# A change to a kernel

A Trainium2 kernel in Tile for eight cores. Each change is traced through the code before it is run; then its result is given, and at the end why.

## The reference

~~~python
import math
import jax, jax.numpy as jnp
from jax import lax
import numpy as np
D_MODEL = 2048
BATCH = 1
SEQ = 512
DEPTH = 1
SGU_WIDTH = D_MODEL // 2
SGU_CHUNK = 128
SGU_GROUPS = 8
SGU_GROUP_DIM = SGU_WIDTH // SGU_GROUPS
HY_WIDTH = D_MODEL // 2
HY_ORDER = 2
HY_SHORT = 3
HY_EMB = 33
HY_BANDS = (HY_EMB - 1) // 2
HY_FILTER_HIDDEN = 64
HY_DIRS = 2
HY_DECAY_TARGET = 1e-2
HY_FAST_DECAY = 0.3
HY_SLOW_DECAY = 1.5
HY_FILTER_INIT_SCALE = 0.05
N_BRANCHES = 2
D_FF = 4 * D_MODEL
IN_WIDTH = 2 * SGU_WIDTH + (HY_ORDER + 1) * HY_WIDTH + N_BRANCHES * D_MODEL
N_MOD = 6
DEEPNORM_ALPHA = (2.0 * DEPTH) ** 0.25
DEEPNORM_BETA = (8.0 * DEPTH) ** -0.25
LN_EPS = 1e-5
kernel_name = "hybrid_gmlp_hyena_deepnorm_adaln_block"
def layer_norm(x, g, b):
    xf = x.astype(jnp.float32)
    mu = jnp.mean(xf, axis=-1, keepdims=True)
    var = jnp.mean(jnp.square(xf - mu), axis=-1, keepdims=True)
    y = (xf - mu) * lax.rsqrt(var + LN_EPS) * g.astype(jnp.float32) + b.astype(jnp.float32)
    return y.astype(x.dtype)
def spatial_gating(u, v, ln_g, ln_b, w_s, b_s):
    bsz, s, _ = v.shape
    n_chunks = s // SGU_CHUNK
    vn = layer_norm(v, ln_g, ln_b).reshape(bsz, n_chunks, SGU_CHUNK, SGU_GROUPS, SGU_GROUP_DIM)
    mixed = jnp.einsum('gqp,bnpgc->bnqgc', w_s, vn) + b_s.T[None, None, :, :, None]
    return u * mixed.reshape(bsz, s, SGU_WIDTH)
def short_conv(z, w, b):
    s = z.shape[1]
    pad = HY_SHORT // 2
    zp = jnp.pad(z, ((0, 0), (pad, HY_SHORT - 1 - pad), (0, 0)))
    return sum(w[j] * zp[:, j:j + s] for j in range(HY_SHORT)) + b
def hyena_filters(L, w1, b1, w2, b2, freq, w3):
    f32 = jnp.float32
    t = jnp.linspace(0.0, 1.0, L, dtype=f32)[:, None]
    omega = 2.0 * math.pi * jnp.arange(L, dtype=f32)[:, None] / L
    bands = jnp.linspace(1e-4, HY_BANDS - 1, HY_BANDS, dtype=f32)[None, :]
    feats = jnp.concatenate([t, jnp.cos(bands * omega), -jnp.sin(bands * omega)], axis=-1)
    fr = freq.astype(f32)
    h = jnp.sin(fr * (feats @ w1.astype(f32) + b1.astype(f32)))
    h = jnp.sin(fr * (h @ w2.astype(f32) + b2.astype(f32)))
    h = h @ w3.astype(f32)
    min_decay = math.log(HY_DECAY_TARGET) / HY_SLOW_DECAY
    max_decay = math.log(HY_DECAY_TARGET) / HY_FAST_DECAY
    deltas = jnp.abs(jnp.linspace(min_decay, max_decay, HY_WIDTH, dtype=f32))
    window = jnp.exp(-t * deltas)
    return h.reshape(L, HY_DIRS, HY_ORDER, HY_WIDTH) * window[:, None, None, :]
def two_sided_spectrum(h_fwd, h_bwd):
    L, ch = h_fwd.shape
    k = jnp.concatenate([h_fwd.at[0].add(h_bwd[0]), jnp.zeros((1, ch), h_fwd.dtype), h_bwd[:0:-1]], axis=0)
    return jnp.fft.rfft(k, axis=0)
def fft_long_conv(u, k_spec, skip):
    L = u.shape[1]
    uf = u.astype(jnp.float32)
    y = jnp.fft.irfft(jnp.fft.rfft(uf, n=2 * L, axis=1) * k_spec[None], n=2 * L, axis=1)[:, :L]
    return (y + uf * skip.astype(jnp.float32)).astype(u.dtype)
def hyena(z, conv_w, conv_b, w1, b1, w2, b2, freq, w3, skip):
    z = short_conv(z, conv_w, conv_b)
    v, x1, x2 = jnp.split(z, HY_ORDER + 1, axis=-1)
    filt = hyena_filters(z.shape[1], w1, b1, w2, b2, freq, w3)
    y = v
    for n, gate in enumerate((x1, x2)):
        k_spec = two_sided_spectrum(filt[:, 0, n], filt[:, 1, n])
        y = gate * fft_long_conv(y, k_spec, skip[n])
    return y
def setup_float32(seed: int = 0) -> dict:
    key = jax.random.key(0)
    keys = iter(jax.random.split(key, 40))
    D = D_MODEL
    L = DEPTH
    def nrm(shape, scale):
        return jax.random.normal(next(keys), shape, jnp.float32) * scale
    return {
        "x": nrm((BATCH, SEQ, D), 1.0),
        "c": nrm((BATCH, D), 1.0),
        "w_ada": nrm((L, D, N_MOD * D), 0.5 * D ** -0.5),
        "b_ada": nrm((L, N_MOD * D), 0.02),
        "w_in": nrm((L, D, IN_WIDTH), D ** -0.5),
        "b_in": nrm((L, IN_WIDTH), 0.02),
        "sgu_ln_g": 1.0 + nrm((L, SGU_WIDTH), 0.05),
        "sgu_ln_b": nrm((L, SGU_WIDTH), 0.02),
        "sgu_w": nrm((L, SGU_GROUPS, SGU_CHUNK, SGU_CHUNK), SGU_CHUNK ** -0.5),
        "sgu_b": 1.0 + nrm((L, SGU_GROUPS, SGU_CHUNK), 0.1),
        "hy_conv_w": nrm((L, HY_SHORT, (HY_ORDER + 1) * HY_WIDTH), HY_SHORT ** -0.5),
        "hy_conv_b": nrm((L, (HY_ORDER + 1) * HY_WIDTH), 0.02),
        "hy_w1": nrm((L, HY_EMB, HY_FILTER_HIDDEN), HY_EMB ** -0.5),
        "hy_b1": nrm((L, HY_FILTER_HIDDEN), 0.1),
        "hy_w2": nrm((L, HY_FILTER_HIDDEN, HY_FILTER_HIDDEN), HY_FILTER_HIDDEN ** -0.5),
        "hy_b2": nrm((L, HY_FILTER_HIDDEN), 0.1),
        "hy_freq": 1.0 + nrm((L, HY_FILTER_HIDDEN), 0.1),
        "hy_w3": nrm((L, HY_FILTER_HIDDEN, HY_DIRS * HY_ORDER * HY_WIDTH), HY_FILTER_INIT_SCALE * HY_FILTER_HIDDEN ** -0.5),
        "hy_skip": nrm((L, HY_ORDER, HY_WIDTH), 0.5),
        "w_branch_a": nrm((L, SGU_WIDTH, D), DEEPNORM_BETA * SGU_WIDTH ** -0.5),
        "w_branch_b": nrm((L, HY_WIDTH, D), DEEPNORM_BETA * HY_WIDTH ** -0.5),
        "w_o": nrm((L, D, D), DEEPNORM_BETA * D ** -0.5),
        "b_o": nrm((L, D), 0.02),
        "ln1_g": 1.0 + nrm((L, D), 0.05),
        "ln1_b": nrm((L, D), 0.02),
        "w_m1": nrm((L, D, D_FF), DEEPNORM_BETA * D ** -0.5),
        "b_m1": nrm((L, D_FF), 0.02),
        "w_m2": nrm((L, D_FF, D), DEEPNORM_BETA * D_FF ** -0.5),
        "b_m2": nrm((L, D), 0.02),
        "ln2_g": 1.0 + nrm((L, D), 0.05),
        "ln2_b": nrm((L, D), 0.02),
    }
def reference_float32(x, c, w_ada, b_ada, w_in, b_in, sgu_ln_g, sgu_ln_b, sgu_w, sgu_b,
              hy_conv_w, hy_conv_b, hy_w1, hy_b1, hy_w2, hy_b2, hy_freq, hy_w3, hy_skip,
              w_branch_a, w_branch_b, w_o, b_o, ln1_g, ln1_b,
              w_m1, b_m1, w_m2, b_m2, ln2_g, ln2_b):
    split_pts = [SGU_WIDTH, 2 * SGU_WIDTH, 2 * SGU_WIDTH + (HY_ORDER + 1) * HY_WIDTH]
    cond = jax.nn.silu(c)
    for l in range(DEPTH):
        mod = (cond @ w_ada[l] + b_ada[l])[:, None, :]
        sh1, sc1, g1, sh2, sc2, g2 = jnp.split(mod, N_MOD, axis=-1)
        h = x * (1.0 + sc1) + sh1
        z = h @ w_in[l] + b_in[l]
        z_u, z_v, z_h, z_g = jnp.split(z, split_pts, axis=-1)
        y_a = spatial_gating(jax.nn.gelu(z_u, approximate=False), jax.nn.gelu(z_v, approximate=False),
                             sgu_ln_g[l], sgu_ln_b[l], sgu_w[l], sgu_b[l]) @ w_branch_a[l]
        y_b = hyena(z_h, hy_conv_w[l], hy_conv_b[l], hy_w1[l], hy_b1[l], hy_w2[l], hy_b2[l],
                    hy_freq[l], hy_w3[l], hy_skip[l]) @ w_branch_b[l]
        gate_a, gate_b = jnp.split(jax.nn.sigmoid(z_g), N_BRANCHES, axis=-1)
        mix = (gate_a * y_a + gate_b * y_b) @ w_o[l] + b_o[l]
        x = layer_norm(DEEPNORM_ALPHA * x + g1 * mix, ln1_g[l], ln1_b[l])
        h = x * (1.0 + sc2) + sh2
        f = jnp.square(jax.nn.relu(h @ w_m1[l] + b_m1[l])) @ w_m2[l] + b_m2[l]
        x = layer_norm(DEEPNORM_ALPHA * x + g2 * f, ln2_g[l], ln2_b[l])
    return x
_drawn_inputs = setup_float32
def setup_float32(seed=0):
    import zlib
    import numpy as np
    out = dict(_drawn_inputs(seed))
    spreads = {}
    factors = {'b_ada': 7.731,
     'b_in': 8.0,
     'sgu_ln_g': 64.0,
     'sgu_ln_b': 200.0,
     'sgu_b': 64.0,
     'hy_conv_w': 2.674,
     'hy_conv_b': 8.0,
     'hy_w1': 4.505,
     'hy_b1': 8.0,
     'hy_w2': 3.888,
     'hy_b2': 8.0,
     'hy_freq': 8.0,
     'hy_w3': 3.717,
     'hy_skip': 2.926,
     'b_o': 45.618,
     'ln1_b': 2.839,
     'b_m1': 8.0,
     'b_m2': 8.0,
     'ln2_b': 2.772}
    for name, (base, spread) in spreads.items():
        noise = np.random.default_rng([zlib.crc32(name.encode()), seed]).standard_normal(out[name].shape)
        drawn = base * np.exp(spread * noise) if base else spread * noise
        out[name] = __import__('jax').numpy.asarray(drawn.astype(out[name].dtype))
    for name, factor in factors.items():
        out[name] = (out[name] * factor).astype(out[name].dtype)
    return out
def setup_inputs():
    return {k: jnp.asarray(v).astype(jnp.bfloat16) for k, v in setup_float32(0).items()}
def reference(**inputs):
    out = reference_float32(**{k: v.astype(jnp.float32) for k, v in inputs.items()})
    return jax.tree.map(lambda v: v.astype(jnp.bfloat16), out)
~~~

## The kernel

This version passes the check below. Parts that the changes do not touch are left out, as marked.

~~~python
import math
from contextlib import contextmanager
import ml_dtypes
import numpy as np
import concourse.bass as bass
import concourse.tile as tile
from concourse import mybir
BF = mybir.dt.bfloat16
F32 = mybir.dt.float32
ACT = mybir.ActivationFunctionType
ALU = mybir.AluOpType
AX = mybir.AxisListType
GROUPS = [list(range(8))]
AXES = ("core_a", "core_b", "hbm")
L = 512
ALPHA = 2.0 ** 0.25
EPS = 1e-5
MAGIC = 1.5 * 2.0 ** 23
def input_shard_spec():
    return {
        "x": (None, AXES, None),
        "c": (None, AXES),
# ... lines 23 to 39 left out
def _split3(a):
    a = a.astype(np.float32)
    hi = a.astype(ml_dtypes.bfloat16)
    r = a - hi.astype(np.float32)
    mid = r.astype(ml_dtypes.bfloat16)
    lo = (r - mid.astype(np.float32)).astype(ml_dtypes.bfloat16)
    return hi, mid, lo
def _tiles(m):
    return np.ascontiguousarray(m.reshape(-1, 128, m.shape[1]).transpose(1, 0, 2))
# ... lines 49 to 75 left out
def kernel(tc, ins, outs):
    nc = tc.nc
    class Ordered:
        def __init__(self, eng, names):
            self.eng, self.names = eng, names
        def __getattr__(self, n):
            f = getattr(self.eng, n)
            if n not in self.names:
                return f
            return lambda *a, **k: tc.keep_in_program_order(f(*a, **k))
# ... lines 86 to 90 left out
    K = {n: nc.inline_tensor(a, name="const_" + n) for n, a in _constants().items()}
    I = {n: a for n, a in ins.items()}
    out = outs[0]
    dma = Ordered(nc.sync, ("dma_start",)).dma_start
    with tc.sbuf_pool(name="sb", bufs=1) as sb, tc.psum_pool(name="ps", bufs=1) as pp:
        def T(shape, dt=F32, name=None, tag=None):
            return sb.tile(list(shape), dt, name=name, tag=tag or name)
        def acc(name):
            return pp.tile([128, 512], F32, name=name, tag="acc", bufs=3)
        def ch(name):
            return pp.tile([128, 512], F32, name=name, tag="ch", bufs=3)
        turn = [0]
        def any_acc(name):
            turn[0] += 1
            return (acc, ch)[turn[0] % 2](name)
        def sm(name, shape=(128, 512), dt=F32):
            return pp.tile(list(shape), dt, name=name, tag="sm", bufs=2)
        def pinned(ins):
            seen = nc.cur_bb.bb.instructions
            at = next(i for i in range(len(seen) - 1, -1, -1) if seen[i] is ins)
            prev = next((i for i in reversed(seen[:at]) if i.engine == ins.engine), None)
            if prev is not None:
                tc.add_manual_dep(ins, prev.name, mybir.DependencyInfo(mybir.DependencyClass.NoSync, mybir.DependencyReason.DATA),
                                  reason="program order")
        @contextmanager
        def block(outs_, n, name):
            with tc.collective(replica_groups=GROUPS, shared_outs=outs_, sems=n, stream=name) as cc:
                for sig in cc.barrier_signals:
                    pinned(sig)
                yield cc
        def send(cc, i, dst, src, sync, pat, form="repeat"):
            inc = cc.remote_dma_broadcast_einops(dst, src, remote_sem=cc.sems[i], **{form: pat})
            pinned(cc.last_trigger.ins)
            cc.wait_inc(cc.sems[i], inc, acquire=[sync])
        def xchg(dst, src, pat, name):
            with block([dst], 1, name) as cc:
                send(cc, 0, dst, src, cc.shared_outs[0], pat)
# ... lines 128 to 132 left out
        def load_wada1(i):
            dma(out=wada1[:, :, i * 1024:(i + 1) * 1024], in_=wav[:, :, i * 1024:(i + 1) * 1024])
# ... lines 135 to 138 left out
        dma(out=xt[:, 0:1024], in_=I["x"][0][:, 0:1024])
# ... lines 140 to 161 left out
        KS = [2 * r + j for j in range(2) for r in range(8)]
        def load_win(k):
            dma(out=win[:, k], in_=w5[k * 128:(k + 1) * 128, :, bass.ds(pid * 128, 128)])
        load_win(0)
        dma(out=xt[:, 1024:2048], in_=I["x"][0][:, 1024:2048])
        w3 = T([64, 4, 128], BF, "w3", tag="a1")
        wind = T([128, 4, 128], BF, "wind", tag="a2")
        skr = T([1, 2, 128], BF, "skr")
        ct = T([128, 16384], BF, "ct")
        xall = rt[:, 8192:16384].rearrange("p (j r f) -> p j r f", r=8, j=2)
        xk = rt[:, 8192:16384].rearrange("p (j r k t) -> p j k r t", r=8, j=2, k=8)
        def xf(k):
            return ct[:, k * 512:(k + 1) * 512]
        wo = ct[:, 8192:12288].rearrange("p (k c) -> p k c", c=256)
        gt = ct[:, 12288:14336].rearrange("p (n a c) -> p n a c", n=4, c=128)
        spec = ct[:, 14336:16384].rearrange("p (k i o c) -> p k i o c", k=4, i=2, o=2)
        et = T([128, 16384], BF, "et")
        kdft = et[:, 0:2048].rearrange("p (i a n f) -> p i a n f", i=2, a=2, n=2)
        fdft = et[:, 4096:6144].rearrange("p (i n f) -> p i n f", i=2, n=2)
        idft = et[:, 6144:8192].rearrange("p (i n f) -> p i n f", i=2, n=4)
        yall = [et[:, 0:4096].rearrange("p (r f) -> p r f", r=8), et[:, 8192:12288].rearrange("p (r f) -> p r f", r=8)]
        wba = et[:, 12288:14336].rearrange("p (k c) -> p k c", c=256)
        wbb = et[:, 14336:16384].rearrange("p (k c) -> p k c", c=256)
        xto = T([128, 2, 512], BF, "xto")
        pxt = [sm(f"pxt{j}", (128, 512), BF) for j in range(2)]
        def transpose_x(j):
            for k in range(8):
                pe.transpose(pxt[j][:, k * 64:(k + 1) * 64], xt[:, (8 * j + k) * 128:(8 * j + k + 1) * 128], eye[0:64, 0:64])
        ones = T([128, 128], BF, "ones")
        v.memset(ones[:], 1.0)
        onesf = T([1, 128], F32, "onesf")
        v.memset(onesf[:], 1.0)
        pc = pp.tile([128, 2], BF, name="pc", tag="ch", bufs=3)
        pe.transpose(pc[:, 0:2], crow[:], eye[0:2, 0:2])
        csil = T([128, 2], BF, "csil")
        s.activation(csil[:], pc[:, 0:2], ACT.Silu)
        transpose_x(0)
        v.tensor_copy(xto[:, 0, :], pxt[0][:])
        mods = T([128, 96], F32, "mods")
        fb = T([64, 3], F32, "fb")
        h1 = T([64, 512], F32, "h1", tag="q4")
        w2 = T([64, 64], F32, "w2")
        def sin_layer(p_in, b, nm):
            y = T([64, 512], F32, "sy" + nm, tag=f"q{b}")
            v.tensor_scalar(y[:], p_in, fb[:, 2:3], fb[:, b:b + 1], ALU.mult, ALU.add)
            n = T([64, 512], F32, "sn" + nm, tag="q2")
            v.tensor_scalar(n[:], y[:], MAGIC, MAGIC, ALU.add, ALU.subtract)
            v.tensor_tensor(y[:], y[:], n[:], ALU.subtract)
            return y
        def first_layer():
            pr0 = pp.tile([128, 4], BF, name="pr0", tag="ch", bufs=3)
            pe.transpose(pr0[0:64, 0:3], rowsf[:], eye[0:3, 0:3])
            col0 = T([64, 3], F32, "col0")
            v.tensor_copy(col0[:], pr0[0:64, 0:3])
            v.tensor_scalar(fb[:, 2:3], col0[:, 2:3], 1.0 / (2 * math.pi), None, ALU.mult)
            v.tensor_scalar(fb[:, 0:2], col0[:, 0:2], fb[:, 2:3], None, ALU.mult)
            p1 = acc("p1")
            for i in range(3):
                pe.matmul(p1[0:64, :], w1[:], feats[:, i, :], start=(i == 0), stop=(i == 2))
            y1 = sin_layer(p1[0:64, :], 0, "1")
            y1s.append(y1)
            v.tensor_copy(w2[:], w2r[:])
        p2 = acc("p2")
        y1s = []
        def second_layer():
            s.activation(h1[:], y1s[0][:], ACT.Sin, scale=6.283185)
            pe.matmul(p2[0:64, :], w2[:], h1[:], start=True, stop=True)
        def modpart(lo, hi, wsl, nm, p=None):
            n = hi - lo
            pm = p or any_acc("pm" + nm)
            for q in range(n):
                for j in range(2):
                    pe.matmul(pm[:, q:q + 1], wsl(j, q), csil[:, j:j + 1], start=(j == 0), stop=(j == 1))
            part = T([128, n], F32, "mpart" + nm)
            s.copy(part[:], pm[:, 0:n])
            return part
        def modsum(al, lo, hi):
            v.tensor_reduce(mods[:, lo:hi], al.rearrange("p r f -> p f r"), AX.X, ALU.add)
            v.tensor_tensor(mods[:, lo:hi], mods[:, lo:hi], badc[:, lo:hi], ALU.add)
        pb = sm("pb", (128, 96), BF)
        badc = T([128, 96], F32, "badc")
        def bias():
            pe.transpose(pb[:], badar[:], eye[0:96, 0:96])
            v.tensor_copy(badc[:], pb[:])
        def mpiece(h, nm, p=None):
            return modpart(0, 16, lambda j, q: wada1[:, j, (q // 8 * 16 + 8 * h + q % 8) * 128:(q // 8 * 16 + 8 * h + q % 8 + 1) * 128], nm, p=p)
        mv = mods[:, 0:32].rearrange("p (s h k) -> p h s k", s=2, h=2)
        bav = badc[:, 0:32].rearrange("p (s h k) -> p h s k", s=2, h=2)
        sc1p = T([128, 16], F32, "sc1p")
        def modsum1(h, al):
            v.tensor_reduce(mv[:, h], al[:].rearrange("p r (s k) -> p s k r", s=2), AX.X, ALU.add)
            v.tensor_tensor(mv[:, h], mv[:, h], bav[:, h], ALU.add)
            v.tensor_scalar(sc1p[:, 8 * h:8 * h + 8], mods[:, 16 + 8 * h:24 + 8 * h], 1.0, None, ALU.add)
        def modulate(k):
            v.tensor_scalar(xf(k).rearrange("p (r t) -> p r t", r=8), xk[:, k // 8, k % 8], sc1p[:, k:k + 1], mods[:, k:k + 1], ALU.mult, ALU.add)
        mpa = mpiece(0, "a")
        v.tensor_copy(win[0:1, 1, 0, 0:1], mpa[0:1, 0:1])
        bias()
        first_layer()
        transpose_x(1)
        s.copy(xto[:, 1, :], pxt[1][:])
        small = []
        small.append(lambda: dma(out=rowsa[0:5, :], in_=bv[0:5120].rearrange("(g c) -> g c", c=1024)[:, bass.ds(pid * 128, 128)]))
        for t in range(3):
            small.append(lambda t=t: dma(out=rowsa[9 + 3 * t:12 + 3 * t, :],
                         in_=I["hy_conv_w"][0, t, :].rearrange("(g c) -> g c", c=1024)[:, bass.ds(pid * 128, 128)]))
        small.append(lambda: dma(out=rowsa[18:21, :], in_=I["hy_conv_b"][0, :].rearrange("(g c) -> g c", c=1024)[:, bass.ds(pid * 128, 128)]))
        vbr = T([1, 128], BF, "vbr")
        small.append(lambda: dma(out=vbr[:], in_=bv[1024:2048][bass.ds(pid * 128, 128)].unsqueeze(0)))
        sgw = T([128, 128], BF, "sgw")
        small.append(lambda: dma(out=sgw[:], in_=I["sgu_w"][0, 0]))
        lbrb = T([1, 128], BF, "lbrb")
        small.append(lambda: dma(out=lbrb[:], in_=I["sgu_ln_b"][:, :]))
        sbrb = T([1, 128], BF, "sbrb")
        small.append(lambda: dma(out=sbrb[:], in_=I["sgu_b"][0]))
        for g in range(2):
            small.append(lambda g=g: dma(out=rowsa[5 + 2 * g:7 + 2 * g, :],
                         in_=bv[5120 + 2048 * g:7168 + 2048 * g][bass.ds(pid * 256, 256)].rearrange("(a b) -> a b", b=128)))
        small.append(lambda: dma(out=rowsb[0:1, :], in_=I["sgu_ln_g"][:, :]))
        small.append(lambda: dma(out=rowsb[1:3, :], in_=I["b_o"][0, :].rearrange("(a b) -> a b", b=128)))
        for j, n in ((24, "ln1_g"), (26, "ln1_b")):
            small.append(lambda j=j, n=n: dma(out=rowsb[j - 21:j - 19, :], in_=I[n][0, bass.ds(pid * 256, 256)].rearrange("(a b) -> a b", b=128)))
        small.append(lambda: dma(out=rowsb[7:15, :], in_=I["b_m1"][0, :].rearrange("(a b) -> a b", b=128)))
        for k in range(1, 16):
            load_win(k)
# ... lines 287 to 289 left out
            elif k == 9:
                dma(out=w3[:], in_=I["hy_w3"][0].rearrange("h (g c) -> h g c", c=1024)[:, :, bass.ds(pid * 128, 128)])
                dma(out=wind[:], in_=K["win"][bass.ds(pid, 1), :, :, :].rearrange("o p n c -> (o p) n c"))
                dma(out=skr[:], in_=I["hy_skip"][:, :, :])
            elif k == 11:
# ... lines 295 to 297 left out
        for g in range(2):
            for q in range(2):
                dma(out=wgt[:, g, 8 * q:8 * q + 8, :], in_=w4[:, g, 8 * q:8 * q + 8, bass.ds(pid * 256, 256)])
                if small:
                    small.pop(0)()
# ... lines 303 to 308 left out
        dma(out=lrow[0:16, :], in_=I["ln1_g"][0, :].rearrange("(a b) -> a b", b=128))
        dma(out=lrow[16:32, :], in_=I["ln1_b"][0, :].rearrange("(a b) -> a b", b=128))
        dma(out=wba, in_=I["w_branch_a"][0].rearrange("(k p) c -> p k c", p=128))
        dma(out=wbb, in_=I["w_branch_b"][0].rearrange("(k p) c -> p k c", p=128))
        wada2 = rt[:].rearrange("p (b j c) -> p b j c", b=4, j=2)
        wm1 = rt[:].rearrange("p (b k c) -> p b k c", b=4, k=16)
        l2r = T([128, 3, 256], BF, "l2r")
        def load_ada(a, z):
            for i in range(a, z):
                dma(out=wada2[:, i], in_=wav[:, :, 4096 + i * 2048:6144 + i * 2048])
        load_ada(0, 2)
        def load_late():
            load_ada(3, 4)
            dma(out=wo, in_=I["w_o"][0].rearrange("(k p) c -> p k c", p=128))
            for j, n in enumerate(("ln2_g", "ln2_b", "b_m2")):
                dma(out=l2r[:, j, :], in_=I[n][:, :].to_broadcast([128, 256]))
        w3p = T([64, 2, 2, 128], BF, "w3p", tag="a3")
        def w3_sums():
            v.tensor_tensor(w3p[:, 0], w3[:, 0:2], w3[:, 2:4], ALU.add)
            v.tensor_tensor(w3p[:, 1], w3[:, 0:2], w3[:, 2:4], ALU.subtract)
        def filt(n):
            p = (acc if n == 2 else sm)(f"pg{n}")
            pe.matmul(p[:], h2f[:, n * 128:(n + 1) * 128], w3p[:].rearrange("h a b c -> h (a b c)"), start=True, stop=True)
            v.tensor_tensor(gt[:, n], p[:].rearrange("p (a c) -> p a c", c=128),
                            wind[:, n, :].unsqueeze(1).to_broadcast([128, 4, 128]), ALU.mult)
            if n == 0:
                v.scalar_tensor_tensor(gt[0:1, 0, 0:2, :], skr[:], 1.0 / 512.0, gt[0:1, 0, 0:2, :], ALU.mult, ALU.add)
        pacc = {g: (ch if g > 1 else acc)(f"pin{g}") for g in range(5)}
        def inproj(k):
            for g in (2, 3, 4, 0):
                pe.matmul(pacc[g][:], win[:, k, g, :], xf(k), start=(k == 0), stop=(k == 15))
            for n in range(4):
                pe.matmul(pacc[1][:, n * 128:(n + 1) * 128], xf(k)[:, n * 128:(n + 1) * 128], win[:, k, 1, :],
                          start=(k == 0 and n == 0), stop=False, skip_group_check=True)
        def spectrum(kt):
            ps = [sm(f"psp{kt}{a}") for a in range(2)]
            for a in range(2):
                for ri in range(2):
                    for n in range(2):
                        pe.matmul(ps[a][:, ri * 256:(ri + 1) * 256], kdft[:, ri, a, n, kt * 128:(kt + 1) * 128],
                                  gt[:, 2 * a + n, 2 * ri:2 * ri + 2, :].rearrange("p a c -> p (a c)"), start=(n == 0), stop=(n == 1))
            se = T([128, 512], F32, f"se{kt}", tag="q3")
            s.copy(se[:], ps[0][:])
            for a, op in ((0, ALU.add), (1, ALU.subtract)):
                v.tensor_tensor(spec[:, kt + 2 * a].rearrange("p a b c -> p (a b c)"), se[:], ps[1][:], op)
        mal = [T([128, 8, 16], F32, f"mal1{h}") for h in range(2)]
        xown = T([128, 8, 2, 64], BF, "xown", tag="st1")
        with block([mal[0][:], mal[1][:], xall, xown[:]], 5, "in") as cc:
            send(cc, 0, mal[0][:], mpa[:], mal[0][:], "R p f -> S p R f")
            send(cc, 1, xall[:, 0], xto[:, 0, :], xall[:, 0], "R p f -> S p R f")
            modsum1(0, mal[0])
            for k in range(8):
                modulate(k)
            inproj(0)
            second_layer()
            y2 = sin_layer(p2[0:64, :], 1, "2")
            for k in range(1, 4):
                inproj(k)
            mpb1 = mpiece(1, "b1", sm("pmb1"))
            h2f = T([64, 512], BF, "h2f", tag="a4")
            s.activation(h2f[:], y2[:], ACT.Sin, scale=6.283185)
            send(cc, 2, mal[1][:], mpb1[:], mal[1][:], "R p f -> S p R f")
            send(cc, 3, xall[:, 1], xto[:, 1, :], xall[:, 1], "R p f -> S p R f")
            send(cc, 4, xown[:].rearrange("p r j t -> p r (j t)"),
                 xto[:].rearrange("p h (s q) -> p (h s) q", s=4), xown[:].rearrange("p r j t -> p r (j t)"),
                 "R p S f -> S p R f", "rearrange")
            for k in range(4, 8):
                inproj(k)
            modsum1(1, mal[1])
            for k in range(8, 16):
                modulate(k)
        for i in range(8, 16):
            inproj(i)
            if i == 10:
                w3_sums()
# ... lines 384 to 392 left out
            if i == 11:
                wsT = T([128, 128], BF, "wsT")
                pwt = sm("pwt", (128, 128), BF)
                pe.transpose(pwt[:], sgw[:], eye[:])
                v.tensor_copy(wsT[:], pwt[:])
            if i == 12:
                prs = sm("prs")
                pe.matmul(prs[0:1, 0:128], ones[:, 0:1], wsT[:], start=True, stop=True)
                rsr = T([1, 128], F32, "rsr", tag="vsq")
                v.tensor_copy(rsr[:], prs[0:1, 0:128])
# ... lines 403 to 423 left out
        def conv_a(g):
            s.activation(zps[g][:, 1:513], pacc[2 + g][:], ACT.Identity, bias=cola[:, 2 + g:3 + g])
            s.activation(c0s[g][:], zps[g][:, 0:512], ACT.Identity, bias=cola[:, 18 + g:19 + g], scale=cola[:, 9 + g:10 + g])
        def conv_v(g):
            zp, c0 = zps[g], c0s[g]
            v.scalar_tensor_tensor(c0[:], zp[:, 1:513], cola[:, 12 + g:13 + g], c0[:], ALU.mult, ALU.add)
            v.scalar_tensor_tensor(zc[:, g, :], zp[:, 2:514], cola[:, 15 + g:16 + g], c0[:], ALU.mult, ALU.add)
        ut = T([128, 4, 128], BF, "ut0", tag="b0")
        x1t = T([128, 4, 128], BF, "x1t", tag="b1")
        def fold(src):
            eo = T([128, 2, 256], BF, f"eo{src}", tag=("b2", "b3")[src])
            v.tensor_tensor(eo[:, 0, :], zc[:, src, 0:256], zc[:, src, 511:255:-1], ALU.add)
            v.tensor_tensor(eo[:, 1, :], zc[:, src, 0:256], zc[:, src, 511:255:-1], ALU.subtract)
            return eo
        def tok_major(src, dst, eo):
            p = sm(f"pzt{src}", (128, 512), BF)
            for n in range(4):
                pe.transpose(p[:, n * 128:(n + 1) * 128], eo[:, n // 2, n % 2 * 128:n % 2 * 128 + 128], eye[:])
            v.tensor_copy(dst[:].rearrange("p n c -> p (n c)"), p[:])
        gates = [[T([128, 512], BF, f"gate{g}{j}") for j in range(2)] for g in range(2)]
        pgt = []
        def gate_steps():
            for g in range(2):
                for j in range(2):
                    p = acc(f"pgt{g}{j}")
                    for k in range(16):
                        pe.matmul(p[:], wgt[:, g, k, j * 128:(j + 1) * 128], xf(k), start=(k == 0), stop=(k == 15))
                        if k == 15:
                            s.activation(gates[g][j][:], p[:], ACT.Sigmoid, bias=cola[:, 5 + 2 * g + j:6 + 2 * g + j])
                        yield
        steps = gate_steps()
        def fill(n):
            for _ in range(n):
                next(steps, None)
# ... lines 458 to 467 left out
        uT = T([128, 512], BF, "uT", tag="a0")
        vg = T([128, 4, 128], F32, "vg", tag="q5")
        vst = T([128, 8], F32, "vst")
        vsq = T([128, 128], F32, "vsq")
        for n in range(4):
            s.activation(vg[:, n, :], pacc[1][:, n * 128:(n + 1) * 128], ACT.Gelu, accum_out=vst[:, n:n + 1])
        s.activation(uT[:], pacc[0][:], ACT.Gelu, bias=cola[:, 0:1])
        for n in range(4):
            s.activation(vsq[:], vg[:, n, :], ACT.Square, accum_out=vst[:, 4 + n:5 + n])
        s.copy(wada2[0:1, 2, 0, 0:1], vst[0:1, 0:1])
        load_ada(2, 3)
        vsa = T([128, 8, 8], F32, "vsa")
        with block([vsa[:], yall[0], yall[1]], 3, "y") as cc:
            send(cc, 0, vsa[:], vst[:], vsa[:], "R p f -> S p R f")
            yfs = [T([128, 4, 128], BF, f"yf{i}", tag=("b3", "a1")[i]) for i in range(2)]
            def forward(o, u):
                pf = [ch(f"pf{o}{i}") for i in range(2)]
                for i in range(2):
                    for kt in range(4):
                        for n in range(2):
                            pe.matmul(pf[i][:, kt * 128:(kt + 1) * 128], fdft[:, i, n, kt * 128:(kt + 1) * 128], u[:, 2 * i + n, :],
                                      start=(n == 0), stop=(n == 1))
                return pf
            def product(o, pf):
                uc = pf[0][:].rearrange("p (k c) -> p k c", c=128)
                us = pf[1][:].rearrange("p (k c) -> p k c", c=128)
                kr = spec[:, :, 0, o, :]
                ki = spec[:, :, 1, o, :]
                tmp = [T([128, 4, 128], BF, f"ct{i}", tag=f"q{i}") for i in range(4)]
                v.tensor_tensor(tmp[0][:], uc, kr, ALU.mult)
                v.tensor_tensor(tmp[3][:], uc, ki, ALU.mult)
                v.tensor_tensor(tmp[1][:], us, ki, ALU.mult)
                v.tensor_tensor(yfs[0][:], tmp[0][:], tmp[1][:], ALU.subtract)
                v.tensor_tensor(tmp[2][:], us, kr, ALU.mult)
                v.tensor_tensor(yfs[1][:], tmp[2][:], tmp[3][:], ALU.add)
# ... lines 503 to 545 left out
            fill(9)
            pmx = sm("pmx")
            for n in range(4):
                pe.matmul(pmx[:, n * 128:(n + 1) * 128], vn[:, n, :], wsT[:], start=True, stop=True)
            mx = T([128, 4, 128], F32, "mx", tag="q4")
            v.scalar_tensor_tensor(mx[:], pmx[:].rearrange("p (n q) -> p n q", q=128), colb[:, 0:1],
                                   rb[:].unsqueeze(1).to_broadcast([128, 4, 128]), ALU.mult, ALU.add)
            ya = T([128, 512], BF, "ya", tag="a3")
            v.tensor_tensor(ya[:], mx[:].rearrange("p n q -> p (n q)"), uT[:], ALU.mult)
            send(cc, 1, yall[0], ya[:], yall[0], "R p f -> S p R f")
            fill(5)
            pi = ch("pi1")
            for i in range(2):
                for kt in range(4):
                    pe.matmul(pi[:, i * 256:(i + 1) * 256], yfs[i][:, kt, :], idft[:, i, kt, :], start=(kt == 0), stop=(kt == 3))
            yb = T([128, 512], BF, "yb", tag="b4")
            di = T([128, 256], F32, "di", tag="q2")
            s.copy(di[:], pi[:, 256:512])
            sd = T([128, 2, 256], F32, "sd", tag="q3")
            v.tensor_tensor(sd[:, 0, :], pi[:, 0:256], di[:], ALU.add)
            v.tensor_tensor(sd[:, 1, :], pi[:, 0:256], di[:], ALU.subtract)
            v.tensor_tensor(yb[:, 0:256], sd[:, 0, :], zc[:, 2, 0:256], ALU.mult)
            v.tensor_tensor(yb[:, 511:255:-1], sd[:, 1, :], zc[:, 2, 511:255:-1], ALU.mult)
            send(cc, 2, yall[1], yb[:], yall[1], "R p f -> S p R f")
            v.tensor_copy(wada2[0:1, 3, 0, 0:1], yb[0:1, 0:1])
            load_late()
        fill(64)
        mpb = modpart(32, 80, lambda j, q: wada2[:, q // 16, j, q % 16 * 128:(q % 16 + 1) * 128], "b")
        malb = T([128, 8, 48], F32, "malb", tag="mal")
        mixall = ct[:, 0:8192].rearrange("p (h r j f) -> p h r j f", h=2, r=8, j=2)
        qall = T([128, 2, 8, 2, 258], BF, "qall", tag="RD")
        stall = T([8, 2, 2, 512], BF, "stall", tag="SZ")
        malg = T([128, 8, 16], F32, "malg")
        ta = T([128, 2, 512], F32, "ta", tag="RJ")
        m1v = I["w_m1"][0].rearrange("(k p) c -> p k c", p=128)
        m2v = I["w_m2"][0].rearrange("(r f p) c -> p f r c", r=8, f=8)
        wm2 = et[:].rearrange("p (f r c) -> p f r c", f=8, r=8)
        def load_wm1(c):
            for q in range(2):
                dma(out=wm1[:, c, 8 * q:8 * q + 8, :], in_=m1v[:, 8 * q:8 * q + 8, c * 256:(c + 1) * 256])
        def bra(h):
            hs = slice(h * 256, (h + 1) * 256)
            for j in range(2):
                p = acc(f"pa{h}{j}")
                for k in range(8):
                    pe.matmul(p[:, 0:256], wba[:, k, j * 128:(j + 1) * 128], yall[0][:, k, hs], start=(k == 0), stop=(k == 7))
                v.tensor_tensor(ta[:, j, hs], p[:, 0:256], gates[0][j][:, hs], ALU.mult)
        lng = T([128, 32], F32, "lng")
        pidv = nc.vector.partition_id()
        own = T([128, 4, 2], F32, "own")
        gall = T([128, 16], F32, "gall")
        ball = T([128, 16], F32, "ball")
        gown = T([128, 2], F32, "gown")
        gbo = T([128, 2], F32, "gbo")
        with block([mixall, qall[:], stall[:], malg[:], malb[:]], 12, "mid") as cc:
            send(cc, 11, malb[:], mpb[:], malb[:], "R p f -> S p R f")
            plr = sm("plr", (128, 32), BF)
            pe.transpose(plr[:], lrow[:], eye[0:32, 0:32])
            v.tensor_copy(lng[:], plr[:])
            bra(0)
            for h in range(2):
                hs = slice(h * 256, (h + 1) * 256)
                for j in range(2):
                    mix = T([128, 256], BF, f"mix{h}{j}", tag=f"b{2 * h + j}")
                    p = ch(f"pbh{h}{j}")
                    for k in range(8):
                        pe.matmul(p[:, 0:256], wbb[:, k, j * 128:(j + 1) * 128], yall[1][:, k, hs], start=(k == 0), stop=(k == 7))
                    tb = T([128, 256], F32, f"tb{j}", tag=("a2", "a4")[j])
                    v.tensor_tensor(tb[:], p[:, 0:256], gates[1][j][:, hs], ALU.mult)
                    v.tensor_tensor(mix[:], tb[:], ta[:, j, hs], ALU.add)
                    send(cc, 2 * h + j, mixall[:, h, :, j, :], mix[:], mixall[:, h, :, j, :], "R p f -> S p R f")
                v.tensor_copy(wm1[0:1, h, 0:16:8, 0:1], mix[0:1, 0:2].unsqueeze(2))
                load_wm1(h)
                if h == 0:
                    bra(1)
            mpg = modpart(80, 96, lambda j, q: wada2[:, 3, j, q * 128:(q + 1) * 128], "g")
            send(cc, 10, malg[:], mpg[:], malg[:], "R p f -> S p R f")
            modsum(malb[:], 32, 80)
            for i in range(3):
                v.tensor_copy(own[:, i, :], mods[:, bass.ds(pidv * 2 + (32 + 16 * i), 2)])
            v.tensor_tensor(gbo[:], own[:, 0, :], colb[:, 1:3], ALU.mult)
            xb = [T([128, 512], F32, f"xb{j}", tag=f"q{2 + j}") for j in range(2)]
            for j in range(2):
                v.tensor_scalar(xb[j][:].rearrange("p (r t) -> p r t", t=64), xown[:, :, j, :], ALPHA, gbo[:, j:j + 1], ALU.mult, ALU.add)
            v.scalar_tensor_tensor(gown[:], own[:, 2, :], 1.0, colb[:, 3:5], ALU.add, ALU.mult)
            v.scalar_tensor_tensor(gall[:], mods[:, 64:80], 1.0, lng[:, 0:16], ALU.add, ALU.mult)
            v.scalar_tensor_tensor(ball[:], mods[:, 64:80], 1.0, lng[:, 16:32], ALU.add, ALU.mult)
            v.tensor_tensor(ball[:], ball[:], mods[:, 48:64], ALU.add)
            qf = qall[:, 0].rearrange("p r j f -> p (r j) f")
            v.tensor_copy(qf[:, :, 256], gall[:])
# ... lines 636 to 639 left out
            def project(h, j):
                hs = slice(h * 256, (h + 1) * 256)
                q = T([128, 256], BF, f"qs{h}{j}", tag=("b4", "a3", "b2", "b3")[2 * h + j])
                p = any_acc(f"po{h}{j}")
                for i, k in enumerate(KS):
                    pe.matmul(p[:, 0:256], wo[:, k, j * 128:(j + 1) * 128], mixall[:, h, k // 2, k % 2, :], start=(i == 0), stop=(i == 15))
                v.scalar_tensor_tensor(r1[:, j, hs], p[:, 0:256], own[:, 0, j:j + 1], xb[j][:, hs], ALU.mult, ALU.add)
                s.activation(q[:], r1[:, j, hs], ACT.Copy, scale=gown[:, j:j + 1])
                v.tensor_copy(rbf[:, j, hs], r1[:, j, hs])
                s.activation(rsq[:, j, hs], r1[:, j, hs], ACT.Square)
                send(cc, 4 + 2 * h + j, qall[:, h, :, j, 0:256], q[:], qall[:, h, :, j, :], "R p f -> S p R f")
                if h == 1:
                    c = 2 + j
                    v.tensor_copy(wm1[0:1, c, 0:16:8, 0:1], q[0:1, 0:2].unsqueeze(2))
                    load_wm1(c)
            def sums(h):
                hs = slice(h * 256, (h + 1) * 256)
                pst = sm(f"pst{h}")
                for i, t in ((0, rbf), (1, rsq)):
                    for j in range(2):
                        pe.matmul(pst[0:1, i * 256:(i + 1) * 256], ones[:, 0:1], t[:, j, hs], start=(j == 0), stop=(j == 1))
                st = T([1, 2, 512], BF, f"st{h}")
                v.tensor_copy(st[:, 0, :], pst[0:1, :])
                v.tensor_tensor(st[:, 1, :], pst[0:1, :], st[:, 0, :], ALU.subtract)
                send(cc, 8 + h, stall[:, h], st[:], stall[:, h], "R p a f -> S (R p) a f")
            project(0, 0)
            project(0, 1)
            project(1, 0)
            sums(0)
            project(1, 1)
            def up(h, f):
                n = 258 if h == 0 else 256
                p = any_acc(f"pm1{h}{f}")
                for i, k in enumerate(KS):
                    pe.matmul(p[:, 0:n], wm1[:, f // 2, k, f % 2 * 128:f % 2 * 128 + 128], qall[:, h, k // 2, k % 2, 0:n],
                              start=(i == 0), stop=(i == 15))
                return p
            pm = {(0, 0): up(0, 0)}
            sums(1)
        modsum(malg[:], 80, 96)
        v.tensor_copy(own[:, 3, :], mods[:, bass.ds(pidv * 2 + 80, 2)])
        mub = T([128, 512], F32, "mub", tag="z0")
        rstd = T([128, 512], F32, "rstd", tag="z1")
        std = T([128, 512], F32, "std", tag="z2")
        var = T([128, 512], F32, "var", tag="q0")
        gb = T([128, 8, 2], F32, "gb")
        rst2 = T([128, 4], F32, "rst2")
        fall0 = T([128, 8, 8, 256], BF, "fall0", tag="RB")
        fall = [fall0[:], ct[:].rearrange("p (f r c) -> p f r c", f=8, r=8)]
        ftb = T([128, 4, 256], BF, "ftb", tag="q1")
        def stats(h):
            hs = slice(h * 256, (h + 1) * 256)
            ps = sm(f"pstb{h}")
            for i in range(2):
                pe.matmul(ps[:], ones[0:8, :], stall[:, h, i, :], start=(i == 0), stop=(i == 1))
            v.tensor_scalar(mub[:, hs], ps[:, 0:256], 1.0 / 2048.0, None, ALU.mult)
            v.tensor_tensor(var[:, hs], mub[:, hs], mub[:, hs], ALU.mult)
            v.scalar_tensor_tensor(var[:, hs], ps[:, 256:512], 1.0 / 2048.0, var[:, hs], ALU.mult, ALU.subtract)
            v.tensor_scalar(var[:, hs], var[:, hs], EPS, None, ALU.add)
            s.activation(std[:, hs], var[:, hs], ACT.Sqrt)
        def tok_scale(h):
            hs = slice(h * 256, (h + 1) * 256)
            pr2 = sm(f"pr2{h}")
            for n in range(2):
                pe.matmul(pr2[:, n:n + 1], rstd[0:1, h * 256 + n * 128:h * 256 + (n + 1) * 128], onesf[0:1, 0:1], start=True, stop=True)
            v.tensor_copy(rst2[:, 2 * h:2 * h + 2], pr2[:, 0:2])
            v.tensor_tensor(rst2[:, 2 * h:2 * h + 2], rst2[:, 2 * h:2 * h + 2], rst2[:, 2 * h:2 * h + 2], ALU.mult)
# ... lines 707 to 712 left out
        def g2_diag():
            v.tensor_scalar(lg[:, 0, :], colb[:, 3:5], ALPHA, None, ALU.mult)
            v.tensor_scalar(lg[:, 1, :], colb[:, 5:7], ALPHA, None, ALU.mult)
            for j in range(2):
                v.tensor_scalar(dg[:, j, :], eye[:], own[:, 3, j:j + 1], None, ALU.mult)
            v.tensor_copy(dgh[:, 0], dg[:])
            v.tensor_tensor(dgh[:, 1], dg[:], dgh[:, 0], ALU.subtract)
        def g2_rows():
            pg2 = sm("pg2")
            for i in range(2):
                pe.matmul(pg2[:, 0:256], ones[:], dgh[:, i].rearrange("p j c -> p (j c)"), start=(i == 0), stop=(i == 1))
            v.tensor_copy(g2b[:], pg2[:, 0:256])
            v.tensor_tensor(gbm2[:], g2b[:], l2r[:, 2, :], ALU.mult)
        def residual(h, j):
            hs = slice(h * 256, (h + 1) * 256)
            v.tensor_tensor(r1[:, j, hs], r1[:, j, hs], mub[:, hs], ALU.subtract)
            v.tensor_tensor(r1[:, j, hs], r1[:, j, hs], rstd[:, hs], ALU.mult)
            v.tensor_scalar(x1[:, j, hs], r1[:, j, hs], lg[:, 0, j:j + 1], lg[:, 1, j:j + 1], ALU.mult, ALU.add)
        sall = [T([128, 8, 2], F32, f"sall{n}") for n in range(4)]
        with block(fall + [sall[0][:]], 17, "ffn") as cc:
            for h in range(2):
                hs = slice(h * 256, (h + 1) * 256)
                for f in range(8):
# ... lines 736 to 744 left out
                    v.scalar_tensor_tensor(a[:], mub[:, hs], gb[:, f, 0:1], p[:, 0:256], ALU.mult, ALU.add)
                    v.scalar_tensor_tensor(a[:], std[:, hs], gb[:, f, 1:2], a[:], ALU.mult, ALU.add)
                    ft = T([128, 256], BF, f"ft{f}", tag=("b4", "a3", "b0", "b1")[f])[:] if f < 4 else ftb[:, f - 4, :]
                    if h == 0:
                        v.tensor_copy(wm2[0:1, f, 0, 0:1], a[0:1, 0:1])
                        dma(out=wm2[:, f], in_=m2v[:, f])
                    s.activation(a[:], a[:], ACT.Relu)
                    s.activation(ft, a[:], ACT.Square)
                    send(cc, 8 * h + f, fall[h][:, f], ft, fall[h][:, f], "R p f -> S p R f")
                    if f == 3:
                        v.reciprocal(rstd[:, hs], std[:, hs])
                    if f == 4 and h == 0:
                        g2_diag()
                    if f == 7:
                        tok_scale(h)
                        if h == 0:
                            g2_rows()
                    if f in (5, 6):
                        residual(h, f - 5)
            base = T([128, 4, 256], F32, "base", tag="RJ")
            oall = T([128, 4, 8, 256], BF, "oall", tag="RD")
            def down(n):
                p = any_acc(f"pm2{n}")
                fo = fall[n // 2][:, :, :, (n % 2) * 128:(n % 2) * 128 + 128]
                for f in range(8):
                    for r in range(8):
                        pe.matmul(p[:, 0:256], fo[:, f, r, :], wm2[:, f, r, :], start=(f == 0 and r == 0), stop=(f == 7 and r == 7))
                    if n == 0 and f < 4:
                        px = sm(f"px1{f}", (128, 256), BF)
                        for j in range(2):
                            pe.transpose(px[:, j * 128:(j + 1) * 128], x1[:, j, f * 128:(f + 1) * 128], eye[:])
# ... lines 776 to 781 left out
                v.tensor_reduce(s2[:, 0:1], r2[:], AX.X, ALU.add)
                s.activation(r2s[:], r2[:], ACT.Square, scale=2048.0 ** -0.5, accum_out=s2[:, 1:2])
                return r2, s2
            def norm(n, r2):
                m2 = T([128, 4], F32, f"m2_{n % 2}")
                v.tensor_reduce(m2[:, 0:2], sall[n][:].rearrange("p r f -> p f r"), AX.X, ALU.add)
                v.scalar_tensor_tensor(m2[:, 2:3], m2[:, 0:1], 1.0 / 2048.0 ** 2, m2[:, 0:1], ALU.mult, ALU.mult)
                v.scalar_tensor_tensor(m2[:, 2:3], m2[:, 1:2], EPS, m2[:, 2:3], ALU.add, ALU.subtract)
                s.activation(m2[:, 2:3], m2[:, 2:3], ACT.Sqrt)
                v.tensor_scalar(m2[:, 0:1], m2[:, 0:1], 1.0 / 2048.0, None, ALU.mult)
                v.scalar_tensor_tensor(r2[:], r2[:], m2[:, 0:1], l2r[:, 0, :], ALU.subtract, ALU.mult)
                v.reciprocal(m2[:, 3:4], m2[:, 2:3])
                yo = T([128, 256], BF, f"yo{n % 2}", tag=f"b{2 + n % 2}")
                v.scalar_tensor_tensor(yo[:], r2[:], m2[:, 3:4], l2r[:, 1, :], ALU.mult, ALU.add)
                return yo
# ... lines 797 to 812 left out
~~~

## The check

Each version is built for the chip and then run in the instruction-level simulator with its race detector on. The run must end, and the outputs must be finite and agree with the reference within bounds. A version can fail by a data race, a semaphore race, a deadlock, NaN or inf, wrong values, a read of memory that it has not written, or a refusal by the build. The simulator fills memory that was never written with NaN and refuses most reads of bytes that still belong to an earlier tile. Tile gives a tile its slot at its first write; tiles of one tag take their slots in the order in which the code first writes them, while other ready work may be reordered; a deadlock over slots is found when the kernel is built. The race detector takes semaphore waits and drains, with what follows from them, as order. Queue order serves between TensorE's matmuls and transposes, except in the row-tile case below; on another engine it does not order a compute instruction's write after an earlier compute instruction's read, whatever the distance. It also counts as data races, when nothing orders them, two engines on one PSUM bank and 32-partition quadrant, reads included; two matmuls from different row tiles of one tiling mode into one bank and quadrant; and two Pool instructions in which different Q7 cores both read or both write the same 16 partitions, the cores being counted from each operand's start partition. A wait on an engine's compute instruction covers its earlier compute instructions. Most reads of SBUF or PSUM bytes last written under another tensor's name are refused, padding included.

## Change 1, to the kernel above

~~~diff
--- before.py
+++ after.py
@@ -184,9 +184,15 @@
         wbb = et[:, 14336:16384].rearrange("p (k c) -> p k c", c=256)
         xto = T([128, 2, 512], BF, "xto")
         pxt = [sm(f"pxt{j}", (128, 512), BF) for j in range(2)]
+        def warm(n):
+            p = acc("warm")
+            for _ in range(n):
+                pe.matmul(p[:], ones[:], wsrc, start=True, stop=True)
         def transpose_x(j):
             for k in range(8):
                 pe.transpose(pxt[j][:, k * 64:(k + 1) * 64], xt[:, (8 * j + k) * 128:(8 * j + k + 1) * 128], eye[0:64, 0:64])
+        wsrc = ct[:, 0:512]
+        v.memset(wsrc, 1.0)
         ones = T([128, 128], BF, "ones")
         v.memset(ones[:], 1.0)
         onesf = T([1, 128], F32, "onesf")
@@ -259,6 +265,7 @@
         bias()
         first_layer()
         transpose_x(1)
+        warm(6)
         s.copy(xto[:, 1, :], pxt[1][:])
         small = []
         small.append(lambda: dma(out=rowsa[0:5, :], in_=bv[0:5120].rearrange("(g c) -> g c", c=1024)[:, bass.ds(pid * 128, 128)]))
@@ -317,11 +324,6 @@
             for i in range(a, z):
                 dma(out=wada2[:, i], in_=wav[:, :, 4096 + i * 2048:6144 + i * 2048])
         load_ada(0, 2)
-        def load_late():
-            load_ada(3, 4)
-            dma(out=wo, in_=I["w_o"][0].rearrange("(k p) c -> p k c", p=128))
-            for j, n in enumerate(("ln2_g", "ln2_b", "b_m2")):
-                dma(out=l2r[:, j, :], in_=I[n][:, :].to_broadcast([128, 256]))
         w3p = T([64, 2, 2, 128], BF, "w3p", tag="a3")
         def w3_sums():
             v.tensor_tensor(w3p[:, 0], w3[:, 0:2], w3[:, 2:4], ALU.add)
@@ -353,25 +355,21 @@
                 v.tensor_tensor(spec[:, kt + 2 * a].rearrange("p a b c -> p (a b c)"), se[:], ps[1][:], op)
         mal = [T([128, 8, 16], F32, f"mal1{h}") for h in range(2)]
         xown = T([128, 8, 2, 64], BF, "xown", tag="st1")
-        with block([mal[0][:], mal[1][:], xall, xown[:]], 5, "in") as cc:
+        with block([mal[0][:], mal[1][:], xall], 4, "in") as cc:
             send(cc, 0, mal[0][:], mpa[:], mal[0][:], "R p f -> S p R f")
             send(cc, 1, xall[:, 0], xto[:, 0, :], xall[:, 0], "R p f -> S p R f")
             modsum1(0, mal[0])
             for k in range(8):
                 modulate(k)
-            inproj(0)
+            for k in range(4):
+                inproj(k)
+            mpb1 = mpiece(1, "b1", sm("pmb1"))
             second_layer()
             y2 = sin_layer(p2[0:64, :], 1, "2")
-            for k in range(1, 4):
-                inproj(k)
-            mpb1 = mpiece(1, "b1", sm("pmb1"))
             h2f = T([64, 512], BF, "h2f", tag="a4")
             s.activation(h2f[:], y2[:], ACT.Sin, scale=6.283185)
             send(cc, 2, mal[1][:], mpb1[:], mal[1][:], "R p f -> S p R f")
             send(cc, 3, xall[:, 1], xto[:, 1, :], xall[:, 1], "R p f -> S p R f")
-            send(cc, 4, xown[:].rearrange("p r j t -> p r (j t)"),
-                 xto[:].rearrange("p h (s q) -> p (h s) q", s=4), xown[:].rearrange("p r j t -> p r (j t)"),
-                 "R p S f -> S p R f", "rearrange")
             for k in range(4, 8):
                 inproj(k)
             modsum1(1, mal[1])
@@ -474,11 +472,15 @@
         s.activation(uT[:], pacc[0][:], ACT.Gelu, bias=cola[:, 0:1])
         for n in range(4):
             s.activation(vsq[:], vg[:, n, :], ACT.Square, accum_out=vst[:, 4 + n:5 + n])
-        s.copy(wada2[0:1, 2, 0, 0:1], vst[0:1, 0:1])
-        load_ada(2, 3)
+        s.copy(wada2[0:1, 2:4, 0, 0:1], vst[0:1, 0:2].unsqueeze(2))
+        load_ada(2, 4)
+        dma(out=wo, in_=I["w_o"][0].rearrange("(k p) c -> p k c", p=128))
         vsa = T([128, 8, 8], F32, "vsa")
-        with block([vsa[:], yall[0], yall[1]], 3, "y") as cc:
+        with block([vsa[:], xown[:], yall[0], yall[1]], 4, "y") as cc:
             send(cc, 0, vsa[:], vst[:], vsa[:], "R p f -> S p R f")
+            send(cc, 3, xown[:].rearrange("p r j t -> p r (j t)"),
+                 xto[:].rearrange("p h (s q) -> p (h s) q", s=4), xown[:].rearrange("p r j t -> p r (j t)"),
+                 "R p S f -> S p R f", "rearrange")
             yfs = [T([128, 4, 128], BF, f"yf{i}", tag=("b3", "a1")[i]) for i in range(2)]
             def forward(o, u):
                 pf = [ch(f"pf{o}{i}") for i in range(2)]
@@ -567,8 +569,6 @@
             v.tensor_tensor(yb[:, 0:256], sd[:, 0, :], zc[:, 2, 0:256], ALU.mult)
             v.tensor_tensor(yb[:, 511:255:-1], sd[:, 1, :], zc[:, 2, 511:255:-1], ALU.mult)
             send(cc, 2, yall[1], yb[:], yall[1], "R p f -> S p R f")
-            v.tensor_copy(wada2[0:1, 3, 0, 0:1], yb[0:1, 0:1])
-            load_late()
         fill(64)
         mpb = modpart(32, 80, lambda j, q: wada2[:, q // 16, j, q % 16 * 128:(q % 16 + 1) * 128], "b")
         malb = T([128, 8, 48], F32, "malb", tag="mal")
@@ -618,8 +618,6 @@
                 load_wm1(h)
                 if h == 0:
                     bra(1)
-            mpg = modpart(80, 96, lambda j, q: wada2[:, 3, j, q * 128:(q + 1) * 128], "g")
-            send(cc, 10, malg[:], mpg[:], malg[:], "R p f -> S p R f")
             modsum(malb[:], 32, 80)
             for i in range(3):
                 v.tensor_copy(own[:, i, :], mods[:, bass.ds(pidv * 2 + (32 + 16 * i), 2)])
@@ -667,6 +665,10 @@
             project(1, 0)
             sums(0)
             project(1, 1)
+            for j, n in enumerate(("ln2_g", "ln2_b", "b_m2")):
+                dma(out=l2r[:, j, :], in_=I[n][:, :].to_broadcast([128, 256]))
+            mpg = modpart(80, 96, lambda j, q: wada2[:, 3, j, q * 128:(q + 1) * 128], "g")
+            send(cc, 10, malg[:], mpg[:], malg[:], "R p f -> S p R f")
             def up(h, f):
                 n = 258 if h == 0 else 256
                 p = any_acc(f"pm1{h}{f}")
@@ -676,8 +678,6 @@
                 return p
             pm = {(0, 0): up(0, 0)}
             sums(1)
-        modsum(malg[:], 80, 96)
-        v.tensor_copy(own[:, 3, :], mods[:, bass.ds(pidv * 2 + 80, 2)])
         mub = T([128, 512], F32, "mub", tag="z0")
         rstd = T([128, 512], F32, "rstd", tag="z1")
         std = T([128, 512], F32, "std", tag="z2")
@@ -751,6 +751,9 @@
                     s.activation(a[:], a[:], ACT.Relu)
                     s.activation(ft, a[:], ACT.Square)
                     send(cc, 8 * h + f, fall[h][:, f], ft, fall[h][:, f], "R p f -> S p R f")
+                    if f == 3 and h == 0:
+                        modsum(malg[:], 80, 96)
+                        v.tensor_copy(own[:, 3, :], mods[:, bass.ds(pidv * 2 + 80, 2)])
                     if f == 3:
                         v.reciprocal(rstd[:, hs], std[:, hs])
                     if f == 4 and h == 0:
~~~

### Trace

1. The diff, hunk by hunk.
 - `warm(n)` is defined: one `acc` tile, n matmuls of `ones` against `wsrc`. `wsrc = ct[:, 0:512]` gets a VectorE memset.
 - `warm(6)` is called after `transpose_x(1)`.
 - `load_late` is deleted (ada block 3, `wo`, the three `l2r` rows).
 - Block "in" drops `xown` and semaphore 4. `second_layer`, `sin_layer` and `mpiece(1)` are reordered around inproj 0 to 3.
 - Before block "y", the marker copy covers `wada2[0:1, 2:4, 0, 0:1]`, `load_ada(2, 4)` follows, then the `wo` DMA. Block "y" gains `xown` on semaphore 3.
 - The old ada block 3 marker and the `load_late()` call go.
 - In "mid", `mpg` and send 10 leave the place before `modsum(malb...)` and reappear after `project(1, 1)`, with the `l2r` DMAs in front.
 - `modsum(malg...)` and `own[:, 3, :]` move into "ffn" at f == 3, h == 0.

2. Does `warm` read unwritten bytes? `v.memset(wsrc, 1.0)` and `v.memset(ones[:], 1.0)` both precede the call and write both operands whole. Later `modulate(0)` writes `xf(0)`, which is the same `ct[:, 0:512]`. The tile is the same one, so the write waits for the six matmuls. Operands are bf16 in SBUF, K = 128, M = 128, N = 512, which is one fp32 bank. Closed by the two memsets.

3. Does `warm` upset the `acc` rotation of 3? First writes in code order: `p1` slot 0, `warm` slot 1, `pacc[0]` slot 2 (g = 0 in `inproj(0)`), `pacc[1]` slot 0 once `p1` is released, `p2` slot 1 once `warm` is released. `p1`'s last readers are in `sin_layer(..., "1")`, which depends on no later slot. `warm` has no reader after its sixth matmul. `mpa` takes `ch`, since `turn[0]` is 1. `p2` is released by the "2" `sin_layer`, before `pg2` needs an `acc` slot. No cycle arises among the printed lines.

4. Does the reorder in "in" lose a value? `y1s[0]` was filled by `first_layer`. `second_layer` writes `h1` from it, then `p2`; `sin_layer` reads `p2`, and `h2f` reads `y2`. Filters and spectra come at i >= 10, after `h2f`. `mpiece(1, "b1", sm("pmb1"))` reads blocks 0:4096 of `wada1` and `csil`, loaded earlier. `pmb1` keeps its place among `sm` first writes. Closed.

5. Semaphores: "in" now has 4 and uses 0, 1, 2, 3. "y" has 4 and uses 0, 3, 1, 2, each once. No index is shared or out of range. `xown` is in the shared outputs of "y", and its source `xto` carries its own tag. `xown` has tag "st1", also used by `st1` in `sums(1)`. `xown`'s last readers are the two `xb` operations in "mid", written before `sums(1)`, so the release precedes the next use. Closed by `v.tensor_scalar(xb[j][:]..., xown[:, :, j, :], ...)`, which comes earlier in code.

6. Marker shapes: `wada2[0:1, 2:4, 0, 0:1]` is [1, 2, 1] and `vst[0:1, 0:2].unsqueeze(2)` is [1, 2, 1]. The store is ScalarE SBUF to SBUF. `load_ada(2, 4)` writes `rt[:, 8192:16384]`, the bytes of `xall`. Readers of `xall` are the sixteen `modulate` calls, all written earlier, and the tracker holds the DMA for them. `wo` occupies `ct[:, 8192:12288]`; `xf(15)` ends at 8192, so there is no overlap with the gate matmuls still running in `fill`. `gt` begins at 12288. Closed.

7. What happens to ada block 3 between its load and its use? Layouts first. `wada2 = rt[:].rearrange("p (b j c) -> p b j c", b=4, j=2)` and `wm1 = rt[:].rearrange("p (b k c) -> p b k c", b=4, k=16)` split the same tile into the same four blocks. With `rt` 16384 wide (`8192:16384` serves b = 2, 3), block 3 is `rt[:, 12288:16384]` under both names.
 Writers of block 3 in order: `load_ada(2, 4)` with i = 3, bringing w_ada columns 4096 + 6144 = 10240 to 12288, that is g2; afterwards `load_wm1(c)` with c = 3.

8. Where is c = 3? In the "mid" loop h = 0 loads c = 0 and h = 1 loads c = 1. In `project(h, j)`: `if h == 1: c = 2 + j`, then a marker `v.tensor_copy(wm1[0:1, c, 0:16:8, 0:1], ...)` and `load_wm1(c)`. `project(1, 0)` gives c = 2 and `project(1, 1)` gives c = 3. The two DMAs with q = 0, 1 cover k = 0 to 15, hence all 4096 columns of block 3.

9. Where is the g2 read now? The new code order is `project(1, 1)`, the three `l2r` DMAs, then `mpg = modpart(80, 96, lambda j, q: wada2[:, 3, j, q * 128:(q + 1) * 128], "g")`. So the read follows the overwrite in code. Before the change, `mpg` stood ahead of every `project`, ahead of the c = 3 load.
 Could the scheduler still run the read first? Dependencies follow code order: a read after a write of the same bytes of `rt` waits for that DMA. The matmuls therefore see w_m1 rows. First trip q = 0, j = 0: stationary `rt[:, 12288:12416]`, which holds k = 0, c = 0:128 of w_m1 block 3. Last trip q = 15, j = 1: `rt[:, 16256:16384]`, k = 15, c = 128:256. No trip reads w_ada.

10. Does this fail as a race or a stale read instead? The DMA is ordered before the matmul by a wait, and the bytes are written through the same tile `rt`, so neither the race detector nor the name check has cause. The data are finite bf16 weights.

11. Does the value reach the output? `mpg` is sent to `malg`; `modsum(malg[:], 80, 96)` sums it into `mods[:, 80:96]`; `own[:, 3, :]` copies two columns; `g2_diag` at f == 4 scales `eye` by them, and `g2_rows` builds `g2b` and `gbm2 = g2b * b_m2`. The g2 gate is thus an unrelated projection of the condition with w_m1 values, whose scale (BETA * D ** -0.5) is comparable with w_ada's 0.5 * D ** -0.5. The output term g2 * f differs by about its own size on every token, and the second layer norm does not remove that. The consuming lines of `down` are partly left out, but the printed g2 rows exist for that term.

12. Remaining places. `modsum(malg...)` at f == 3, h == 0 precedes `g2_diag` at f == 4, so `own[:, 3]` is written before use. `malg` arrives on semaphore 10 of "mid", whose wait goes with `send(cc, 10, ...)`. The `l2r` rows are loaded before `g2_rows` reads `l2r[:, 2, :]`. `mpg` takes one more turn of `any_acc` after the projections, released by `s.copy(part...)`. Nothing here stops the run.

13. Weighing: slots, semaphores, operands and unwritten reads close above. The overwritten g2 weights are certain on every schedule, raise no error, and leave finite values. The forecast is a run that ends with an output away from the reference.

Verdict before the run: it gives wrong values (chance of passing: 4 in 100).

### Result

The version gave wrong values.

~~~text
AssertionError: relative error 1.554843e-01 > 2e-2
assert 0.15548426533013512 < 0.02
~~~

## Trying a fix

Step 9 found it: `mpg` reads block 3 of `wada2` after `load_wm1(3)` in `project(1, 1)`. Hence relative error 0.15548426533013512 against the limit 0.02. The repair keeps the deferral, but issues `mpg` and send 10 between `sums(0)` and `project(1, 1)`.

~~~diff
--- before.py
+++ after.py
@@ -665,9 +665,9 @@
             project(1, 0)
             sums(0)
+            mpg = modpart(80, 96, lambda j, q: wada2[:, 3, j, q * 128:(q + 1) * 128], "g")
+            send(cc, 10, malg[:], mpg[:], malg[:], "R p f -> S p R f")
             project(1, 1)
             for j, n in enumerate(("ln2_g", "ln2_b", "b_m2")):
                 dma(out=l2r[:, j, :], in_=I[n][:, :].to_broadcast([128, 256]))
-            mpg = modpart(80, 96, lambda j, q: wada2[:, 3, j, q * 128:(q + 1) * 128], "g")
-            send(cc, 10, malg[:], mpg[:], malg[:], "R p f -> S p R f")
             def up(h, f):
                 n = 258 if h == 0 else 256
~~~

The marker copy and both DMAs of `load_wm1(3)` now follow the `mpg` matmuls in code, so they wait for those reads, and w_ada reaches `malg`. The projection of `mpg` and that of `project(1, 1)` swap turns between `acc` and `ch`; each slot is still released by its own readers, and `up(0, 0)` keeps its turn. Send 10 keeps its semaphore. The remaining risk is a second fault in the moved loads or in `xown` that the wrong values hid. Chance of passing: 88 in 100.

The patched version passed the check.

The run confirms that the swapped `acc` and `ch` turns and the moved send pass; it was not run on a chip. The patch cures the fault: g2 is now read from w_ada. It gives up part of the deferral: `mpg` comes after `project(1, 0)` and `sums(0)`, no longer after `project(1, 1)`, so `load_wm1(3)` waits for its matmuls. The warm-up, `xown` and load hunks passed only together.

## Why change 1 failed

Dependencies follow code order over the same bytes, whichever view names them. The rule comes from the code and Tile's tracking. Before the change, `mpg` stood ahead of every `project`, so the marker and DMAs of block 3 waited for its matmuls. A chip would execute the same ordered program and produce the same wrong g2 (not run).

The trace in hindsight. Steps 7 to 9 decided it, and step 10 rightly excluded a race.

Step 3's claim on `p2` holds: `(acc if n == 2 else sm)` gives `acc` to the tile named `pg2`, and its matmul reads `h2f`, which is made from `y2`, so `sin_layer` has read `p2` before `pg2` is first written.

One detail of step 4 is false: `mpiece(1, ...)` does not read all of columns 0:4096 of `wada1`. With h = 1 its index gives only 1024:2048 and 3072:4096. The step's conclusion does not depend on it.

Step 6 on `xf(15)` recounts correctly, 16 × 512 = 8192. Step 11's size estimate was a guess; the message settles that the error exceeds the bound. The patched version passes with the slot, semaphore and marker changes of steps 3, 5 and 6 in place, which agrees with their finding no fault there.

To carry over. When a read is moved later in a kernel where two views share one tile, list every write to those bytes, under either view's name, between the old place and the new one, with the loop index that selects the block.
